# A change to a kernel

A Trainium2 kernel in Tile. Each change is traced through the code before it is run; then its result is given, and at the end why.

## The inputs

From the reference program:

~~~python
D_MODEL = 1024
BATCH = 1
SEQ = 1024
DEPTH = 1
CHUNK = 64
LEFT_CHUNKS = 8
BAND_CHUNKS = LEFT_CHUNKS + 1
BAND = BAND_CHUNKS * CHUNK
N_HEADS = 8
HEAD_DIM = 64
ATTN_WIDTH = N_HEADS * HEAD_DIM
MAX_REL = 128
N_REL = CHUNK + MAX_REL
ATTN_SCALE = 1.0 / math.sqrt(HEAD_DIM)
NEG_INF = -1e30
SSM_WIDTH = 512
SSM_GROUP = 16
SSM_GROUPS = SSM_WIDTH // SSM_GROUP
SSM_STATE = 64
DT_MIN = 0.001
DT_MAX = 0.1
NORM_EPS = 1e-6
IN_COLS = 4 * ATTN_WIDTH + 2 * SSM_WIDTH + 2 * D_MODEL
SPLITS = list(np.cumsum([ATTN_WIDTH, ATTN_WIDTH, ATTN_WIDTH, ATTN_WIDTH, SSM_WIDTH, SSM_WIDTH, D_MODEL])[:])
kernel_name = "hybrid_band_attn_s5_gated_block"
~~~

The reference program's inputs, by name, type and shape:

~~~text
x: float32 [1, 1024, 1024]
norm_gain: float32 [1, 1024]
w_in: float32 [1, 1024, 5120]
rel_bias: float32 [1, 8, 192]
ssm_a_re: float32 [1, 32, 64]
ssm_a_im: float32 [1, 32, 64]
ssm_log_dt: float32 [1, 32]
ssm_b_re: float32 [1, 32, 64, 16]
ssm_b_im: float32 [1, 32, 64, 16]
ssm_c_re: float32 [1, 32, 16, 64]
ssm_c_im: float32 [1, 32, 16, 64]
ssm_d: float32 [1, 512]
w_glu: float32 [1, 512, 1024]
b_glu: float32 [1, 1024]
w_attn_out: float32 [1, 512, 1024]
w_ssm_out: float32 [1, 512, 1024]
gate_bias: float32 [1, 2048]
w_out: float32 [1, 1024, 1024]
final_gain: float32 [1024]
~~~

## The kernel

This version passes the check below.

~~~python
import math
from contextlib import ExitStack
import concourse.bass as bass
import concourse.tile as tile
from concourse import mybir
from concourse._compat import with_exitstack
from concourse.masks import make_identity
F32 = mybir.dt.float32
F32R = mybir.dt.float32r
I32 = mybir.dt.int32
AF = mybir.ActivationFunctionType
ALU = mybir.AluOpType
PSUM = bass.MemoryType.PSUM
DRAM = bass.MemoryType.DRAM
P = 128
L = 1024
D = 1024
KT = D // P
HALF = 512
NH = 8
DH = 64
GC = 16
NS = 64
T8 = 8
NJ = L // T8
NP = 16
MAGIC = 12582912.0
RATE_SSM = 4.0
RATE_ATT = 1.0
ATT_ENG = [None, {mybir.EngineType.PE}, {mybir.EngineType.PE, mybir.EngineType.DVE}, {mybir.EngineType.PE, mybir.EngineType.DVE, mybir.EngineType.Activation}, {mybir.EngineType.PE, mybir.EngineType.Activation}]
FINE = 1
ATTM = 1
YP = 1
LAG = 2
STM = 1
SSMM = 0
SSM_STEPS = [10, 4, 4, 0, 2, 28, 22, 4]
XTB = 2
PL = 1
PL0 = 1
NEWT = 1
NWARM = 8
HPV = 1
PATTERN = "STSTT"
VB = 8
NHOLD = 1
NPM = 3
NPB = 6
NGA = 5
WVP = 0
@with_exitstack
def trunk_kernel(ctx: ExitStack, tc: tile.TileContext, x, x_t, ng, w_m, w_v, bias, a_re, a_im, log_dt,
                 b_re, b_im, c_re, c_im, d_gc, w_glu, b_glu, w_ao, w_so, gate_b, w_out, fg, out):
    nc = tc.nc
    vec, act, pool, pe = nc.vector, nc.scalar, nc.gpsimd, nc.tensor
    const = ctx.enter_context(tc.tile_pool(name="const", bufs=1))
    h16 = ctx.enter_context(tc.tile_pool(name="h16", bufs=4))
    wp = ctx.enter_context(tc.tile_pool(name="wp", bufs=2))
    vp = ctx.enter_context(tc.tile_pool(name="vp", bufs=8))
    zp = ctx.enter_context(tc.tile_pool(name="zp", bufs=4))
    dr = ctx.enter_context(tc.tile_pool(name="dr", bufs=1, space=DRAM))
    ps_m = ctx.enter_context(tc.tile_pool(name="ps_m", bufs=NPM, space=PSUM))
    ps_2 = ctx.enter_context(tc.tile_pool(name="ps_2", bufs=5 - NPM, space=PSUM))
    ps_t = ctx.enter_context(tc.tile_pool(name="ps_t", bufs=2, space=PSUM))
    ps_v = ctx.enter_context(tc.tile_pool(name="ps_v", bufs=1, space=PSUM))
    def pm():
        return ps_m.tile([P, HALF], F32, tag="mm", name="mm")
    def pt():
        return ps_t.tile([P, HALF], F32, tag="pt", name="pt")
    ident = const.tile([P, P], F32, name="ident")
    make_identity(nc, ident)
    ones = const.tile([P, P], F32, name="ones")
    vec.memset(ones, 1.0)
    ng_c = const.tile([P, KT], F32, name="ng_c")
    wps = pt()
    for n in range(NWARM):
        pe.transpose(wps[:, :P], ident, ident)
    warm = const.tile([P, 1], F32, name="warm")
    vec.memset(warm, 0.0)
    act.activation(out=warm, in_=warm, func=AF.Sqrt)
    def tt(o, a, b, op, eng=None):
        (eng or vec).tensor_tensor(out=o, in0=a, in1=b, op=op)
    def ts(o, a, s1, op0, s2=None, op1=None, eng=None):
        if op1 is None:
            (eng or vec).tensor_scalar(out=o, in0=a, scalar1=s1, scalar2=None, op0=op0)
        else:
            (eng or vec).tensor_scalar(out=o, in0=a, scalar1=s1, scalar2=s2, op0=op0, op1=op1)
    def stt(o, a, s, b, op0, op1):
        vec.scalar_tensor_tensor(out=o, in0=a, scalar=s, in1=b, op0=op0, op1=op1)
    MUL, ADD, SUB = ALU.mult, ALU.add, ALU.subtract
    def split_hi(hi, src):
        act.activation(out=hi, in_=src, func=AF.Copy)
    def split_lo(lo, src, hi, eng=None):
        (eng or vec).tensor_tensor(out=lo, in0=src, in1=hi.bitcast(F32), op=SUB)
    def mm3(ps, lh, ll, rh, rl, first, last):
        pe.matmul(ps, lh, rh, start=first, stop=False)
        pe.matmul(ps, lh, rl, start=False, stop=False)
        pe.matmul(ps, ll, rh, start=False, stop=last)
    def rsqrt_mean(pool_, ss, n, eps):
        w = ss.shape[1]
        c = "c" if w <= 4 else "r"
        v, r, u = (pool_.tile([P, 4 if w <= 4 else w], F32, tag=f"rs_{c}{j}", name="rs")[:, :w] for j in range(3))
        ts(v, ss, 1.0 / n, MUL, eps, ADD)
        vec.reciprocal(out=u, in_=v)
        act.activation(out=r, in_=u, func=AF.Sqrt)
        if w == 1:
            stt(u, r, v, r, MUL, MUL)
        else:
            tt(u, r, r, MUL)
            tt(u, u, v, MUL)
        ts(u, u, -0.5, MUL, 1.5, ADD)
        tt(r, r, u, MUL)
        return r
    def w_dma(src):
        def go():
            raw = wp.tile([P, D], F32, tag="w_raw", name="w_raw", bufs=1)
            nc.sync.dma_start(out=raw, in_=src)
            return raw
        return go
    def w_split(raw):
        hi = wp.tile([P, D], F32R, tag="w_hi", name="w_hi")
        lo = wp.tile([P, D], F32R, tag="w_lo", name="w_lo")
        split_hi(hi, raw)
        split_lo(lo, raw, hi)
        return hi.rearrange("p (k m) -> p k m", m=P), lo.rearrange("p (k m) -> p k m", m=P)
    class Stream:
        def __init__(self):
            self.w = None
            self.raw = None
        def start(self, task):
            self.w = task[1](task[0]())
        def run(self, tasks, after=None):
            for n, (_, _, run, ny) in enumerate(tasks):
                nxt = tasks[n + 1] if n + 1 < len(tasks) else after
                w, raw = self.w, None
                if nxt is not None:
                    with tc.high_priority():
                        raw = nxt[0]()
                for i, _ in enumerate(run(w)):
                    if i == max(ny // 2 - 1, 0) and nxt is not None:
                        with tc.high_priority():
                            self.w = nxt[1](raw)
                    yield
    stream = Stream()
    hT = []
    def proj(w, half):
        wh, wl = w
        ps = pm()
        sl = slice(half * HALF, (half + 1) * HALF)
        for k in range(KT):
            q, r = divmod(k, 4)
            mm3(ps, wh[:, k, :], wl[:, k, :], hT[0][q][:, r, sl], hT[1][q][:, r, sl], k == 0, k == KT - 1)
            if k % FINE == FINE - 1 and k < KT - 1:
                yield None
        yield ps
    def proj_task(src, evac):
        def run(w):
            for half in range(2):
                for ps in proj(w, half):
                    if ps is not None:
                        evac(half, ps)
                    yield
        return (w_dma(src), w_split, run, 2 * KT // FINE)
    def drive(main, back, rate):
        acc = 0.0
        for _ in main:
            acc += rate() if callable(rate) else rate
            while acc >= 1.0:
                next(back, None)
                acc -= 1.0
    sp = {}
    def ssm_params(tp, cpool):
        n2 = [P, NP]
        def ct(name, shape=n2):
            return cpool.tile(list(shape), F32, name=name)
        cnt = [0]
        blk = []
        def tmp(shape=n2, dt=F32):
            n = 1
            for z in shape[1:]:
                n *= z
            if not blk or cnt[0] + n > D:
                blk.append(tp.tile([P, D], F32, tag=("uu", "m", "el", "hs")[len(blk)], name="prm"))
                cnt[0] = 0
            v = blk[-1][:, cnt[0]:cnt[0] + n]
            cnt[0] += n
            if len(shape) == 3:
                v = v.rearrange("p (a b) -> p a b", a=shape[1])
            return v if dt == F32 else v.bitcast(dt)
        def exp_(o, xin):
            xc, k, r, p_, k1 = tmp(), tmp(), tmp(), tmp(), tmp()
            e1, e2 = tmp(n2, I32), tmp(n2, I32)
            ts(xc, xin, 173.0, ALU.min, -173.0, ALU.max)
            ts(k, xc, 1.4426950408889634, MUL, MAGIC, ADD)
            ts(k, k, -MAGIC, ADD)
            stt(r, k, -0.693359375, xc, MUL, ADD)
            stt(r, k, 2.12194440e-4, r, MUL, ADD)
            ts(p_, r, 1.0 / 5040.0, MUL)
            for c in (1.0 / 720, 1.0 / 120, 1.0 / 24, 1.0 / 6, 0.5, 1.0):
                stt(p_, p_, c, r, ADD, MUL)
            ts(k1, k, 0.5, MUL, MAGIC, ADD)
            ts(k1, k1, -MAGIC, ADD)
            tt(k, k, k1, SUB)
            ts(k1, k1, 127.0, ADD)
            ts(e1, k1, 8388608.0, MUL)
            ts(k, k, 127.0, ADD)
            ts(e2, k, 8388608.0, MUL)
            stt(o, p_, 1.0, e1.bitcast(F32), ADD, MUL)
            tt(o, o, e2.bitcast(F32), MUL)
        def cmul(orr, oi, ar, ai, br, bi, shape):
            t1, t2 = tmp(shape), tmp(shape)
            tt(t1, ar, br, MUL)
            tt(t2, ai, bi, MUL)
            tt(orr, t1, t2, SUB)
            t3, t4 = tmp(shape), tmp(shape)
            tt(t3, ar, bi, MUL)
            tt(t4, ai, br, MUL)
            tt(oi, t3, t4, ADD)
        lre, lim, ldt = tmp(), tmp(), tmp()
        bre, bim = tmp([P, NP, GC]), tmp([P, NP, GC])
        cre, cim = ct("c_re", [P, NP, GC]), ct("c_im", [P, NP, GC])
        for o, s in ((lre, a_re), (lim, a_im), (ldt, log_dt), (bre, b_re), (bim, b_im), (cre, c_re), (cim, c_im)):
            nc.scalar.dma_start(out=o, in_=s)
        dt, xr, mag, th = tmp(), tmp(), tmp(), tmp()
        exp_(dt, ldt)
        tt(xr, lre, dt, MUL)
        exp_(mag, xr)
        tt(th, lim, dt, MUL)
        k, r, r2, s, c = tmp(), tmp(), tmp(), tmp(), tmp()
        ts(k, th, 0.6366197723675814, MUL, MAGIC, ADD)
        ts(k, k, -MAGIC, ADD)
        stt(r, k, -1.5703125, th, MUL, ADD)
        stt(r, k, -4.8375129699707031e-4, r, MUL, ADD)
        stt(r, k, -7.5495243072509766e-8, r, MUL, ADD)
        stt(r, k, -2.5631600e-12, r, MUL, ADD)
        tt(r2, r, r, MUL)
        ts(s, r2, 2.7557319e-6, MUL)
        for cc in (-1.9841270e-4, 8.3333333e-3, -1.6666667e-1):
            stt(s, s, cc, r2, ADD, MUL)
        stt(s, s, 1.0, r, ADD, MUL)
        ts(c, r2, -2.7557319e-7, MUL)
        for cc in (2.4801587e-5, -1.3888889e-3, 4.1666667e-2, -0.5):
            stt(c, c, cc, r2, ADD, MUL)
        ts(c, c, 1.0, ADD)
        q, b2, sw, nsw, sg = tmp(), tmp(), tmp(), tmp(), tmp()
        ts(q, k, 0.25, MUL, -0.375, ADD)
        ts(q, q, MAGIC, ADD)
        ts(q, q, -MAGIC, ADD)
        stt(q, q, -4.0, k, MUL, ADD)
        ts(b2, q, 2.0, ALU.is_ge)
        stt(sw, b2, -2.0, q, MUL, ADD)
        ts(nsw, sw, -1.0, MUL, 1.0, ADD)
        cs, sn, t1, t2 = tmp(), tmp(), tmp(), tmp()
        tt(t1, s, nsw, MUL)
        tt(t2, c, sw, MUL)
        tt(sn, t1, t2, ADD)
        t3, t4 = tmp(), tmp()
        tt(t3, c, nsw, MUL)
        tt(t4, s, sw, MUL)
        tt(cs, t3, t4, ADD)
        ts(sg, b2, -2.0, MUL, 1.0, ADD)
        tt(sn, sn, sg, MUL)
        tt(sg, sw, b2, SUB)
        tt(sg, sg, sg, MUL)
        ts(sg, sg, -2.0, MUL, 1.0, ADD)
        tt(cs, cs, sg, MUL)
        pwr, pwi = ct("pwr", [P, 9, NP]), ct("pwi", [P, 9, NP])
        vec.memset(pwr[:, 0, :], 1.0)
        vec.memset(pwi[:, 0, :], 0.0)
        tt(pwr[:, 1, :], mag, cs, MUL)
        tt(pwi[:, 1, :], mag, sn, MUL)
        for n in (1, 2, 4):
            sh = [P, n, NP]
            cmul(pwr[:, n + 1:2 * n + 1, :], pwi[:, n + 1:2 * n + 1, :], pwr[:, 1:n + 1, :], pwi[:, 1:n + 1, :],
                 pwr[:, n:n + 1, :].broadcast_to(sh), pwi[:, n:n + 1, :].broadcast_to(sh), sh)
        nr, den, fr, fi = tmp(), tmp(), tmp(), tmp()
        ts(nr, pwr[:, 1, :], -1.0, ADD)
        ni = pwi[:, 1, :]
        tt(t1, lre, lre, MUL)
        tt(t2, lim, lim, MUL)
        tt(den, t1, t2, ADD)
        vec.reciprocal(out=den, in_=den)
        tt(t1, nr, lre, MUL)
        tt(t2, ni, lim, MUL)
        tt(fr, t1, t2, ADD)
        tt(fr, fr, den, MUL)
        tt(t3, ni, lre, MUL)
        tt(t4, nr, lim, MUL)
        tt(fi, t3, t4, SUB)
        tt(fi, fi, den, MUL)
        bbr, bbi = ct("bbr", [P, NP, GC]), ct("bbi", [P, NP, GC])
        sh = [P, NP, GC]
        cmul(bbr, bbi, fr.unsqueeze(2).broadcast_to(sh), fi.unsqueeze(2).broadcast_to(sh), bre, bim, sh)
        m8 = ct("m8")
        tt(m8, mag, mag, MUL)
        tt(m8, m8, m8, MUL)
        tt(m8, m8, m8, MUL)
        mur, mui = ct("mur", [P, 7, NP]), ct("mui", [P, 7, NP])
        def sqr(orr, oi, ar, ai):
            u1, u2, u3 = tmp(), tmp(), tmp()
            tt(u1, ar, ar, MUL)
            tt(u2, ai, ai, MUL)
            stt(u3, ar, 2.0, ai, MUL, MUL)
            g = tmp()
            tt(g, u1, u2, ADD)
            ts(g, g, -1.0, MUL, 2.0, ADD)
            tt(u1, u1, u2, SUB)
            tt(orr, u1, g, MUL)
            tt(oi, u3, g, MUL)
        x1, y1, x2, y2 = tmp(), tmp(), tmp(), tmp()
        sqr(x1, y1, cs, sn)
        sqr(x2, y2, x1, y1)
        sqr(mur[:, 0, :], mui[:, 0, :], x2, y2)
        for n in range(1, 7):
            sqr(mur[:, n, :], mui[:, n, :], mur[:, n - 1, :], mui[:, n - 1, :])
        dsb = ct("dsb", [GC, 2 * NP])
        nc.scalar.dma_start(out=dsb, in_=d_gc)
        ddg = ct("ddg", [GC, 2 * NP, GC])
        sh = [GC, 2 * NP, GC]
        tt(ddg, ident[:GC, :GC].unsqueeze(1).broadcast_to(sh), dsb.unsqueeze(2).broadcast_to(sh), MUL)
        sp.update(cre=cre, cim=cim, pwr=pwr, pwi=pwi, bbr=bbr, bbi=bbi, m8=m8, mur=mur, mui=mui, ddg=ddg)
    u_dr = [dr.tile([T8, P, NJ], F32, name=f"u_dr{b}") for b in range(4)]
    y_dr = [dr.tile([T8, P, NJ], F32, name=f"y_dr{b}") for b in range(4)]
    k_dr = [dr.tile([GC, 8, 2 * T8 - 1, GC], F32, name=f"k_dr{b}") for b in range(4)]
    def steps(n):
        for _ in range(SSM_STEPS[n]):
            yield
    def ssm_batch(b, sb, u_ready):
        pr = slice(4 * b, 4 * b + 4)
        v4 = "p a (t c) -> p a t c"
        def tmp(shape, i):
            z = sb.tile([P, 4 * 9 * GC], F32, tag=f"tmp{i}", name=f"tmp{i}")
            n = 1
            for s in shape[1:]:
                n *= s
            v = z[:, :n]
            if len(shape) == 4:
                return v.rearrange("p (a b c) -> p a b c", a=shape[1], b=shape[2])
            return v.rearrange("p (a b) -> p a b", a=shape[1])
        def cmul(orr, oi, ar, ai, br, bi, shape, conj=False):
            t1, t2 = tmp(shape, 0), tmp(shape, 1)
            tt(t1, ar, br, MUL)
            tt(t2, ai, bi, MUL)
            tt(orr, t1, t2, ADD if conj else SUB)
            t3, t4 = tmp(shape, 0), tmp(shape, 1)
            tt(t3, ai, br, MUL)
            tt(t4, ar, bi, MUL)
            tt(oi, t3, t4, SUB if conj else ADD)
        sh = [P, 4, T8, GC]
        er = sb.tile([P, 4, T8 * GC], F32, tag="er", name="er")
        ei = sb.tile([P, 4, T8 * GC], F32, tag="ei", name="ei")
        lam = [sp[n][:, 0:T8, pr].rearrange("p t g -> p g t").unsqueeze(3).broadcast_to(sh) for n in ("pwr", "pwi")]
        bb = [sp[n][:, pr, :].unsqueeze(2).broadcast_to(sh) for n in ("bbr", "bbi")]
        cmul(er.rearrange(v4, c=GC), ei.rearrange(v4, c=GC), lam[0], lam[1], bb[0], bb[1], sh)
        sh = [P, 4, 9, GC]
        qr = sb.tile([P, 4, 9 * GC], F32, tag="rr", name="qr")
        qi = sb.tile([P, 4, 9 * GC], F32, tag="ri", name="qi")
        lam = [sp[n][:, :, pr].rearrange("p t g -> p g t").unsqueeze(3).broadcast_to(sh) for n in ("pwr", "pwi")]
        cc = [sp[n][:, pr, :].unsqueeze(2).broadcast_to(sh) for n in ("cre", "cim")]
        cmul(qr.rearrange(v4, c=GC), qi.rearrange(v4, c=GC), lam[0], lam[1], cc[0], cc[1], sh)
        yield from steps(0)
        el = sb.tile([P, 4, 2, 2, NS], F32, tag="el", name="el")
        for hp in range(2):
            tp = pt().rearrange("p (a g r s) -> p a g r s", a=2, g=2, r=2)
            for a in range(2):
                for ri_, e in enumerate((er, ei)):
                    pe.transpose(tp[:, a, :, ri_, :], e[:, 2 * hp + a, :], ident)
            act.copy(out=el[:, 2 * hp:2 * hp + 2], in_=tp)
        qs = sb.tile([P, 4, 2, 9 * GC], F32, tag="qs", name="qs")
        bs = sb.tile([P, 4, 2, GC], F32, tag="bs", name="bs")
        for g in range(2):
            src = slice(64 * g, 64 * g + 64)
            act.copy(out=qs[0:64, :, g, :], in_=qr[src])
            act.mul(out=qs[64:128, :, g, :], in_=qi[src], mul=-1.0)
            act.copy(out=bs[0:64, :, g, :], in_=sp["bbr"][src, pr, :])
            act.copy(out=bs[64:128, :, g, :], in_=sp["bbi"][src, pr, :])
        yield from steps(2)
        kt = sb.tile([GC, 8, T8, GC], F32, tag="hs", name="kt")
        for hp in range(2):
            kp = pt()
            for i in range(4):
                a, g = 2 * hp + i // 2, i % 2
                pe.matmul(kp[:GC, i * P:(i + 1) * P], bs[:, a, g, :], qs[:, a, g, 0:P], start=True, stop=True)
            act.copy(out=kt[:, 4 * hp:4 * hp + 4].rearrange("c g t k -> c (g t k)"), in_=kp[:GC])
        tt(kt[:, :, 0, :], kt[:, :, 0, :], sp["ddg"][:, 8 * b:8 * b + 8, :], ADD)
        m = sb.tile([P, 8, T8, GC], F32, tag="m", name="m")
        nc.gpsimd.dma_start(out=k_dr[b][:, :, T8 - 1:, :], in_=kt)
        for r in range(T8):
            nc.gpsimd.dma_start(out=m[r * GC:(r + 1) * GC], in_=k_dr[b][:, :, r:r + T8, :])
        yield from steps(7)
        while not u_ready():
            yield
        uu = sb.tile([P, 8, NJ], F32, tag="uu", name="uu")
        nc.sync.dma_start(out=uu, in_=u_dr[b].rearrange("s (c g) j -> (s c) g j", g=8))
        tr = sb.tile([P, 4, NJ], F32, tag="tr", name="tr")
        ti = sb.tile([P, 4, NJ], F32, tag="ti", name="ti")
        vec.memset(tr[:, :, 0:1], 1.0)
        vec.memset(ti[:, :, 0:1], 0.0)
        for lv in range(7):
            n = 1 << lv
            sh = [P, 4, n]
            cmul(tr[:, :, n:2 * n], ti[:, :, n:2 * n], tr[:, :, 0:n], ti[:, :, 0:n],
                 sp["mur"][:, lv, pr].unsqueeze(2).broadcast_to(sh), sp["mui"][:, lv, pr].unsqueeze(2).broadcast_to(sh), sh)
        yield from steps(1)
        pe2 = [ps_2.tile([P, 4, NJ], F32, tag="s", name="b2") for _ in range(2)]
        for g in range(2):
            for a in range(4):
                pe.matmul(pe2[g][:, a, :], el[:, a, g].rearrange("p r s -> p (r s)"), uu[:, 2 * a + g, :],
                          start=True, stop=True)
        er = sb.tile([P, 4, NJ], F32, tag="er", name="sr")
        ei = sb.tile([P, 4, NJ], F32, tag="ei", name="si")
        for g in range(2):
            d = slice(64 * g, 64 * g + 64)
            act.copy(out=er[d], in_=pe2[g][0:64])
            act.copy(out=ei[d], in_=pe2[g][64:128])
        rr = sb.tile([P, 4, NJ], F32, tag="rr", name="rr")
        ri = sb.tile([P, 4, NJ], F32, tag="ri", name="ri")
        vec.memset(rr[:, :, 0:1], 0.0)
        vec.memset(ri[:, :, 0:1], 0.0)
        n = NJ - 1
        cmul(rr[:, :, 1:], ri[:, :, 1:], er[:, :, :n], ei[:, :, :n], tr[:, :, 1:], ti[:, :, 1:], [P, 4, n], conj=True)
        fr = sb.tile([P, 4, NJ], F32, tag="er", name="fr")
        fi = sb.tile([P, 4, NJ], F32, tag="ei", name="fi")
        for a in range(4):
            m8 = sp["m8"][:, 4 * b + a:4 * b + a + 1].broadcast_to([P, NJ])
            for o, i_ in ((fr, rr), (fi, ri)):
                vec.tensor_tensor_scan(out=o[:, a, :], data0=m8, data1=i_[:, a, :], initial=0.0, op0=MUL, op1=ADD)
        cmul(rr, ri, fr, fi, tr, ti, [P, 4, NJ])
        yield from steps(6)
        hs = sb.tile([P, 4, 2, NJ], F32, tag="hs", name="hs")
        for g in range(2):
            src = slice(64 * g, 64 * g + 64)
            act.copy(out=hs[0:64, :, g, :], in_=rr[src])
            act.copy(out=hs[64:128, :, g, :], in_=ri[src])
        yield from steps(3)
        yt = sb.tile([P, 8, NJ], F32, tag="yt", name="yt")
        for hp in range(2):
            py = pt()
            for i in range(4):
                a, g = 2 * hp + i // 2, i % 2
                o = py[:, i * P:(i + 1) * P]
                pe.matmul(o, m[:, 2 * a + g].rearrange("p t c -> p (t c)"), uu[:, 2 * a + g, :], start=True, stop=False)
                pe.matmul(o, qs[:, a, g, GC:], hs[:, a, g, :], start=False, stop=True)
            act.activation(out=yt[:, 4 * hp:4 * hp + 4, :].rearrange("p g j -> p (g j)"), in_=py, func=AF.Gelu_apprx_tanh)
        nc.sync.dma_start(out=y_dr[b].rearrange("t (c g) j -> (t c) g j", g=8), in_=yt)
        yield from steps(4)
    V, za = [], [None] * 4
    sb_cm = tc.tile_pool(name="ssm", bufs=1, side="right")
    sb = sb_cm.__enter__()
    xp_cm = tc.tile_pool(name="xp", bufs=1, side="right")
    xp = xp_cm.__enter__()
    xt = {}
    def load_x(i):
        a = vp.tile([P, D], F32, tag="v", name="x") if i else xp.tile([P, D], F32, tag="x0", name="x0")
        nc.sync.dma_start(out=a, in_=x[i * P:(i + 1) * P, :])
        xt[i] = a
    xts = {}
    def load_xt(i):
        xts[i] = xp.tile([P, KT, P], F32, tag="xt", name="xt", bufs=XTB)
        nc.sync.dma_start(out=xts[i], in_=x_t[i])
    wv, wv_h, wv_l = [], [], []
    def load_wv(i):
        raw = vp.tile([P, 2, HALF], F32, tag="v", name="wv_raw")
        nc.sync.dma_start(out=raw, in_=w_v[:, 2 * i:2 * i + 2, :])
        wv.append(raw)
    def hi_wv(i):
        if i < 2:
            hi = wp.tile([P, 2, HALF], F32R, tag="w_hi", name="wv_hi")
        else:
            hi = zp.tile([P, 2, HALF], F32R, tag="z", name="wv_hi2")
        split_hi(hi, wv[i])
        wv_h.append(hi)
    def lo_wv(i, eng=None):
        if i < 2:
            lo = wp.tile([P, 2, HALF], F32R, tag="w_lo", name="wv_lo")
        else:
            lo = zp.tile([P, 2, HALF], F32R, tag="z", name="wv_lo2")
        split_lo(lo, wv[i], wv_h[i], eng)
        wv_l.append(lo)
    for j in range(2):
        hT.append([h16.tile([P, 4, L], F32R, tag="h16", name=f"hT{j}{q}") for q in range(2)])
    last_norm, last_sq = [None], [None]
    def squares(tiles):
        ss = xp.tile([P, 4], F32, tag="ss", name="ss")
        for j, i in enumerate(tiles):
            a = xt.pop(i)
            last_sq[0] = act.activation(out=a, in_=a, func=AF.Square, accum_out=ss[:, j:j + 1])
        return ss
    def factors(ss, n):
        inv = rsqrt_mean(xp, ss[:, :n], D, 1e-6)
        dg = xp.tile([P, 2, P], F32, tag="dg", name="dg")
        bc = pt()
        for j in range(n):
            ts(dg[:, j, :], ident, inv[:, j:j + 1], MUL)
        pe.matmul(bc[:, :n * P], ones, dg[:, :n, :].rearrange("p a b -> p (a b)"), start=True, stop=True)
        return bc
    def factors_t(i):
        sq = xp.tile([P, KT, P], F32, tag="x0", name="sq")
        bc = pt()
        for q in range(2):
            act.activation(out=sq[:, 4 * q:4 * q + 4, :], in_=xts[i][:, 4 * q:4 * q + 4, :], func=AF.Square)
            for k in range(4 * q, 4 * q + 4):
                pe.matmul(bc[:, :P], ones, sq[:, k, :], start=k == 0, stop=k == KT - 1)
        gain(i, 0)
        gain(i, 1)
        return rsqrt_mean(xp, bc[:, :P], D, 1e-6)
    def gain(i, q):
        xg = xts[i][:, 4 * q:4 * q + 4, :]
        tt(xg, xg, ng_c[:, 4 * q:4 * q + 4].unsqueeze(2).broadcast_to([P, 4, P]), MUL, pool)
    def scale(i, q, bc, gained):
        xg = xts[i][:, 4 * q:4 * q + 4, :]
        if gained:
            last_norm[0] = vec.tensor_tensor(out=xg, in0=xg, in1=bc.unsqueeze(1).broadcast_to([P, 4, P]), op=MUL)
        else:
            for k in range(4):
                stt(xg[:, k, :], xg[:, k, :], ng_c[:, 4 * q + k:4 * q + k + 1], bc, MUL, MUL)
        return xg
    def hi_h(i, q, xg):
        split_hi(hT[0][q][:, :, i * P:(i + 1) * P], xg)
    def lo_h(i, q, xg):
        sl = slice(i * P, (i + 1) * P)
        split_lo(hT[1][q][:, :, sl], xg, hT[0][q][:, :, sl])
    def norm_x(tiles):
        ss = squares(tiles)
        for i in tiles:
            gain(i, 0)
            gain(i, 1)
        bc = factors(ss, len(tiles))
        for j, i in enumerate(tiles):
            for q in range(2):
                xg = scale(i, q, bc[:, j * P:(j + 1) * P], True)
                hi_h(i, q, xg)
                lo_h(i, q, xg)
    def v_tile(i):
        ps = pm()
        sl = slice(i * P, (i + 1) * P)
        for k in range(KT):
            q, r = divmod(k, 4)
            mm3(ps, hT[0][q][:, r, sl], hT[1][q][:, r, sl], wv_h[k // 2][:, k % 2, :], wv_l[k // 2][:, k % 2, :],
                k == 0, k == KT - 1)
            yield
        vt = vp.tile([P, NH, 2, DH], F32R, tag="v", name="vt")
        pv = ps.rearrange("p (h d) -> p h d", h=NH)
        split_hi(vt[:, :, 0, :], pv)
        split_lo(vt[:, :, 1, :], pv, vt[:, :, 0, :])
        V.append(vt)
        yield
    def z_task(dst, i, src):
        def evac(half, ps):
            if half == 0:
                dst[i] = zp.tile([P, L], F32, tag="z", name="z")
            act.activation(out=dst[i][:, half * HALF:(half + 1) * HALF], in_=ps, func=AF.Silu)
        return proj_task(src, evac)
    u_done = [False] * 4
    def u_task(b):
        box = {}
        def evac(half, ps):
            if half == 0:
                box["us"] = sb.tile([P, T8, NJ], F32, tag="yt", name="us")
            us = box["us"]
            act.copy(out=us[:, :, half * 64:half * 64 + 64],
                     in_=ps.rearrange("c (j s) -> c s j", s=T8)[:, ::-1, :])
            if half == 1:
                nc.sync.dma_start(out=u_dr[b].rearrange("s p j -> p s j"), in_=us)
                u_done[b] = True
        return proj_task(w_m[b], evac)
    def ssm_all():
        yield from steps(5)
        zero = sb.tile([GC, 8, T8 - 1, GC], F32, tag="hs", name="zero")
        pool.memset(zero, 0.0)
        with tc.issue_after(last_sq[0].ins):
            for b in range(4):
                nc.scalar.dma_start(out=k_dr[b][:, :, 0:T8 - 1, :], in_=zero)
        for b in range(4):
            yield from ssm_batch(b, sb, lambda: u_done[b])
    qk_pools = [None, None]
    pairs = {}
    qk_done = set()
    def qk_tasks(p):
        hs = pairs[p] = [{}, {}]
        def evac_q(half, ps):
            if half == 0:
                bp = qk_pools[p % 2]
                ql = bp.tile([P, L], F32R, tag="blk", name="ql")
                for e in range(2):
                    hs[e]["ql"] = ql
                    hs[e]["qq"] = bp.tile([P, L], F32R, tag="blk", name="qq")
                    hs[e]["k2"] = bp.tile([P, L], F32R, tag="blk", name="k2")
            sl = slice(half * HALF, (half + 1) * HALF)
            for e in range(2):
                own, oth = slice(64 * e, 64 * e + 64), slice(64 - 64 * e, 128 - 64 * e)
                qq, ql = hs[e]["qq"], hs[e]["ql"]
                act.activation(out=qq[own, sl], in_=ps[own], func=AF.Copy, scale=0.125)
                act.activation(out=qq[oth, sl], in_=ps[own], func=AF.Copy, scale=0.125)
                stt(ql[own, sl], ps[own], 0.125, qq[own, sl].bitcast(F32), MUL, SUB)
        def evac_k(half, ps):
            sl = slice(half * HALF, (half + 1) * HALF)
            for e in range(2):
                own, oth = slice(64 * e, 64 * e + 64), slice(64 - 64 * e, 128 - 64 * e)
                k2 = hs[e]["k2"]
                act.activation(out=k2[own, sl], in_=ps[own], func=AF.Copy)
                tt(k2[oth, sl], ps[own], k2[own, sl].bitcast(F32), SUB)
            if half == 1:
                qk_done.add(p)
        return [proj_task(w_m[8 + 2 * p], evac_q), proj_task(w_m[9 + 2 * p], evac_k)]
    nc.scalar.dma_start(out=ng_c, in_=ng)
    u_tasks = [u_task(b) for b in range(4)]
    back = None
    ET = mybir.EngineType
    load_xt(0)
    load_wv(0)
    load_wv(1)
    load_xt(1)
    load_wv(2)
    load_wv(3)
    load_x(2)
    load_x(3)
    load_xt(2)
    load_xt(3)
    with tc.manual_schedule(engines={ET.PE, ET.DVE, ET.Activation, ET.Pool}) if STM else ExitStack():
        bc = factors_t(0)
        hi_wv(0)
        lo_wv(0)
        xg = [scale(0, 0, bc, True)]
        hi_h(0, 0, xg[0])
        xg.append(scale(0, 1, bc, True))
        hi_wv(1)
        lo_h(0, 0, xg[0])
        hi_h(0, 1, xg[1])
        lo_h(0, 1, xg[1])
        lo_wv(1)
        v0 = v_tile(0)
        for _ in range(4):
            next(v0)
        bc = factors_t(1)
        hi_wv(2)
        lo_wv(2)
        next(v0)
        next(v0)
        hi_wv(3)
        lo_wv(3)
        next(v0)
        next(v0)
        for q in range(2):
            xg = scale(1, q, bc, True)
            hi_h(1, q, xg)
            lo_h(1, q, xg)
        for _ in v0:
            pass
    norm_x([2, 3])
    for i in range(1, KT):
        if i == 1:
            load_x(4)
            load_x(5)
            load_xt(4)
            load_xt(5)
            norm_x([4, 5])
            for t in (6, 7):
                load_x(t)
                load_xt(t)
            norm_x([6, 7])
            xp_cm.__exit__(None, None, None)
            with tc.issue_after(last_norm[0].ins), tc.issue_after(last_sq[0].ins):
                ssm_params(sb, sb)
            back = ssm_all()
        for n, _ in enumerate(v_tile(i)):
            if n == 0 and i == KT - 1:
                first_raw = u_tasks[0][0]()
                stream.w = u_tasks[0][1](first_raw)
            if i >= VB and n % 4 == 3:
                next(back, None)
    z_tasks = [z_task(za, m, w_m[4 + m]) for m in range(4)]
    qk0_cm = tc.tile_pool(name="blk0", bufs=5)
    qk_pools[0] = qk0_cm.__enter__()
    zs_dr = [dr.tile([P, L], F32, name=f"zs_dr{m}") for m in range(4)]
    def zs_task(m):
        box = {}
        def evac(half, ps):
            if half == 0:
                box["z"] = qk_pools[0].tile([P, L], F32, tag="blk", name="zst")
            z = box["z"]
            act.activation(out=z[:, half * HALF:(half + 1) * HALF], in_=ps, func=AF.Silu)
            if half == 1:
                nc.sync.dma_start(out=zs_dr[m], in_=z)
        return proj_task(w_m[16 + m], evac)
    tasks = u_tasks + z_tasks + [zs_task(m) for m in range(4)] + qk_tasks(0)
    nxt = qk_tasks(1)
    with tc.manual_schedule(engines=ATT_ENG[SSMM]) if SSMM else ExitStack():
        drive(stream.run(tasks, nxt[0]), back, RATE_SSM * FINE / 4)
        for _ in back:
            pass
    sb_cm.__exit__(None, None, None)
    qk1_cm = tc.tile_pool(name="blk1", reuse_waits="tile", bufs=5)
    qk_pools[1] = qk1_cm.__enter__()
    at_cm = tc.tile_pool(name="at", reuse_waits="tile", bufs=2)
    at = at_cm.__enter__()
    def load_bias(h):
        bt = at.tile([P, 640], F32, tag="bias", name="bias")
        nc.sync.dma_start(out=bt, in_=bias[h])
        pool.memset(bt[0:64, 576:640], -1e30)
        pool.memset(bt[64:128, 0:64], -1e30)
        return bt
    def scores(h, i, bt, probs):
        hd = pairs[h // 2][h % 2]
        e = h % 2
        own = slice(64 * e, 64 * e + 64)
        nk = min(i, 4) + 1
        w, k0 = nk * P, (i - nk + 1) * P
        qsl = slice(i * P, (i + 1) * P)
        nb, cw = (2, w // 2) if nk == 5 else (1, w)
        pr = at.tile([P, 640], F32, tag="p", name="p", bufs=NPB)
        mx = at.tile([P, 2], F32, tag="mx", name="mx", bufs=4)
        sm = at.tile([P, 1], F32, tag="sm", name="sm", bufs=4)
        for c in range(nb):
            ps = ps_2.tile([P, HALF], F32, tag="s", name="s")[:, :cw]
            ksl = slice(k0 + c * cw, k0 + (c + 1) * cw)
            pe.matmul(ps, hd["qq"][:, qsl], hd["k2"][:, ksl], start=True, stop=False)
            pe.matmul(ps, hd["ql"][own, qsl], hd["k2"][own, ksl], start=False, stop=True)
            vec.tensor_tensor_reduce(out=pr[:, c * cw:(c + 1) * cw], in0=ps,
                                     in1=bt[:, 640 - w + c * cw:640 - w + (c + 1) * cw],
                                     scale=1.0, scalar=-3.0e38, op0=ADD, op1=ALU.max, accum_out=mx[:, c:c + 1])
        if nb == 2:
            ts(mx[:, 0:1], mx[:, 0:1], mx[:, 1:2], ALU.max, -1.0, MUL)
        else:
            ts(mx[:, 0:1], mx[:, 0:1], -1.0, MUL)
        act.activation(out=pr[:, :w], in_=pr[:, :w], func=AF.Exp, bias=mx[:, 0:1], accum_out=sm)
        vec.reciprocal(out=sm, in_=sm)
        pool.tensor_scalar(out=pr[:, :w], in0=pr[:, :w], scalar1=sm, scalar2=1.0, op0=MUL, op1=MUL)
        probs[h, i] = pr
    last_turn, last_act = [None], [None]
    class Values:
        def __init__(self):
            self.turned = []
        def turn(self, h, i, blocks, first, last):
            if first:
                self.po = ps_v.tile([P, HALF], F32, tag="pv", name="pv")
            tp = pt()
            n = 0
            for kt_, qs_ in blocks:
                for q in qs_:
                    k = kt_ - max(q - 4, 0)
                    last_turn[0] = pe.transpose(tp[:, n:n + P], probs[h, q][:, k * P:(k + 1) * P], ident).ins
                    n += P
            th = at.tile([P, HALF], F32R, tag="th", name="th", bufs=PL + 1)
            tl = at.tile([P, HALF], F32R, tag="tl", name="tl", bufs=PL + 1)
            with tc.high_priority(HPV):
                split_hi(th[:, :n], tp[:, :n])
                split_lo(tl[:, :n], tp[:, :n], th[:, :n])
            self.turned.append((h, i, blocks, self.po, first, last, th, tl))
        def prod(self):
            h, i, blocks, po, first, last, th, tl = self.turned.pop(0)
            c0 = 0
            for n, (kt_, qs_) in enumerate(blocks):
                w = len(qs_) * P
                o = po[:, (qs_[0] % 4) * P:(qs_[0] % 4) * P + w]
                lhs = V[kt_][:, h].rearrange("p r d -> p (r d)")
                cs = slice(c0, c0 + w)
                c0 += w
                pe.matmul(o, lhs, th[:, cs], start=first and n == 0, stop=False)
                pe.matmul(o, lhs, tl[:, cs], start=False, stop=last and n == len(blocks) - 1)
            if last:
                own = slice(64 * (h % 2), 64 * (h % 2) + 64)
                z = za[h // 2]
                sl = slice((i // 4) * HALF, (i // 4 + 1) * HALF)
                y = at.tile([P, HALF], F32, tag="y", name="y", bufs=1)
                last_act[0] = act.copy(out=y[own], in_=po[64:128]).ins
                tt(y[own], po[0:64], y[own], ADD)
                tt(z[own, sl], z[own, sl], y[own], MUL, pool if YP else vec)
    gb = const.tile([P, 2 * KT], F32, name="gb")
    nc.scalar.dma_start(out=gb, in_=gate_b)
    bg = const.tile([P, KT], F32, name="bg")
    nc.scalar.dma_start(out=bg, in_=b_glu)
    mg = [None] * KT
    def ga_task(m, bp):
        def evac(half, ps):
            if half == 0:
                mg[m] = bp().tile([P, L], F32, tag="blk", name="mg")
            o = mg[m][:, half * HALF:(half + 1) * HALF]
            act.activation(out=o, in_=ps, func=AF.Identity, bias=gb[:, m:m + 1])
        return proj_task(w_m[20 + m], evac)
    ga = [ga_task(m, lambda: qk_pools[0]) for m in range(5)] + [ga_task(m, lambda: qk_pools[1]) for m in range(5, KT)]
    probs = {}
    bts = {}
    def turns(i):
        if i == 0:
            return [[(0, [0, 1]), (1, [1])]]
        if i == 2:
            return [[(0, [2, 3]), (1, [2, 3])], [(2, [2, 3]), (3, [3])]]
        return [[(i - 3, [i, i + 1]), (i - 2, [i, i + 1])], [(i - 1, [i, i + 1]), (i, [i, i + 1])],
                [(i - 4, [i]), (i + 1, [i + 1])]]
    def attention():
        vals = Values()
        def score(u):
            for q in range(2):
                h, i = u // 4, 2 * (u % 4) + q
                if h not in bts:
                    bts[h] = load_bias(h)
                scores(h, i, bts[h], probs)
                yield
        def value(u):
            h, i = u // 4, 2 * (u % 4)
            gr = turns(i)
            for n, g in enumerate(gr):
                vals.turn(h, i, g, i % 4 == 0 and n == 0, i % 4 == 2 and n == len(gr) - 1)
                yield
            for q in range(2):
                del probs[h, i + q]
        for u in range(4 * NH + LAG):
            sc = score(u) if u < 4 * NH else iter(())
            va = value(u - LAG) if u >= LAG else iter(())
            while u < 4 * NH and u // 8 not in qk_done:
                yield
            for c in PATTERN:
                if c == "S":
                    if next(sc, sc) is not sc:
                        yield
                else:
                    if next(va, va) is not va:
                        yield
                    if len(vals.turned) > PL - 1 + (c == "T" and PL0):
                        vals.prod()
                        yield
            for _ in va:
                assert False
            for _ in sc:
                assert False
        while vals.turned:
            vals.prod()
            yield
    att = attention()
    tasks = nxt
    man = tc.manual_schedule(engines=ATT_ENG[ATTM]) if ATTM else ExitStack()
    with man:
        for p in range(4):
            nxt = qk_tasks(p + 2) if p < 2 else ga[:NGA] if p < 3 else ga[NGA:NGA + 1] + [None]
            units = 52 + (-14 if p == 0 else 14 if p == 3 else 0) * LAG / 2
            drive(stream.run(tasks, nxt[0]), att, RATE_ATT * units / (len(tasks) * 2 * KT / FINE))
            tasks = nxt
        for _ in att:
            pass
    at_cm.__exit__(None, None, None)
    rest_cm = tc.tile_pool(name="rest", reuse_waits="tile", bufs=2)
    rest = rest_cm.__enter__()
    def split_y(raws):
        hs, ls = [], []
        for r in raws:
            hi = vp.tile([P, L], F32R, tag="v", name="y_hi")
            lo = vp.tile([P, L], F32R, tag="v", name="y_lo")
            split_hi(hi, r)
            split_lo(lo, r, hi)
            hs.append(hi)
            ls.append(lo)
        return hs, ls
    def o_dma(src):
        def go():
            raw = rest.tile([P, HALF], F32, tag="o_raw", name="o_raw")
            nc.sync.dma_start(out=raw, in_=src)
            return raw
        return go
    def o_split(raw):
        hi = rest.tile([P, HALF], F32R, tag="o_hi", name="o_hi")
        lo = rest.tile([P, HALF], F32R, tag="o_lo", name="o_lo")
        split_hi(hi, raw)
        split_lo(lo, raw, hi)
        return hi.rearrange("p (k m) -> p k m", m=P), lo.rearrange("p (k m) -> p k m", m=P)
    def o_task(src, y, evac):
        def run(w):
            yh, yl = y
            for half in range(2):
                ps = pm()
                sl = slice(half * HALF, (half + 1) * HALF)
                for k in range(4):
                    mm3(ps, w[0][:, k, :], w[1][:, k, :], yh[k][:, sl], yl[k][:, sl], k == 0, k == 3)
                evac(half, ps)
                yield
        return (o_dma(src), o_split, run, 2)
    def a_task(m, y):
        def evac(half, ps):
            sl = slice(half * HALF, (half + 1) * HALF)
            with tc.issue_after(last_act[0]):
                act.activation(out=mg[m][:, sl], in_=mg[m][:, sl], func=AF.Sigmoid)
            tt(mg[m][:, sl], ps, mg[m][:, sl], MUL)
        return o_task(w_ao[m], y, evac)
    def gs_tasks(m, y):
        sgs = {}
        def evac_g(half, ps):
            sgs[half] = rest.tile([P, HALF], F32, tag="sg", name="sg", bufs=6)
            act.activation(out=sgs[half], in_=ps, func=AF.Sigmoid, bias=gb[:, KT + m:KT + m + 1])
        def evac(half, ps):
            sl = slice(half * HALF, (half + 1) * HALF)
            tt(sgs[half], ps, sgs[half], MUL)
            tt(mg[m][:, sl], mg[m][:, sl], sgs[half], ADD)
        return [proj_task(w_m[28 + m], evac_g), o_task(w_so[m], y, evac)]
    ya, ys = [[], []], [[], []]
    zs = [None] * 4
    yg = [[], []]
    def glu_tasks(m):
        sgs = {}
        def evac_b(half, ps):
            sgs[half] = rest.tile([P, HALF], F32, tag="sg", name="sg", bufs=6)
            act.activation(out=sgs[half], in_=ps, func=AF.Sigmoid, bias=bg[:, 4 + m:5 + m])
        def evac_a(half, ps):
            sl = slice(half * HALF, (half + 1) * HALF)
            if half == 0:
                zs[m] = zp.tile([P, L], F32, tag="z", name="zs")
                nc.sync.dma_start(out=zs[m], in_=zs_dr[m])
            stt(sgs[half], ps, bg[:, m:m + 1], sgs[half], ADD, MUL)
            tt(zs[m][:, sl], zs[m][:, sl], sgs[half], MUL)
        return [o_task(w_glu[4 + m], yg, evac_b), o_task(w_glu[m], yg, evac_a)]
    gs = [gs_tasks(m, ys) for m in range(KT)]
    glu = [t for m in range(4) for t in glu_tasks(m)]
    seq = ga[NGA:] + [a_task(m, ya) for m in range(KT)] + [gs[0][0]]
    tail = [gs[1][0]]
    for m in range(KT):
        tail.append(gs[m][1])
        if m + 2 < KT:
            tail.append(gs[m + 2][0])
    hs, ls = split_y(za)
    ya[0].extend(hs)
    ya[1].extend(ls)
    gen = stream.run(seq, glu[0])
    for _ in range(4 * KT // FINE):
        if NHOLD:
            with tc.issue_after(last_turn[0]):
                next(gen)
        else:
            next(gen)
    for _ in gen:
        pass
    for b in range(4):
        yr = rest.tile([P, T8, NJ], F32, tag="yr", name="yr")
        nc.sync.dma_start(out=yr, in_=y_dr[b].rearrange("t p j -> p t j"))
        src = yr.rearrange("c t j -> c j t")
        hi = vp.tile([P, L], F32R, tag="v", name="g_hi")
        lo = vp.tile([P, L], F32R, tag="v", name="g_lo")
        v3 = "c (j t) -> c j t"
        split_hi(hi.rearrange(v3, t=T8), src)
        split_lo(lo.rearrange(v3, t=T8), src, hi.rearrange(v3, t=T8))
        yg[0].append(hi)
        yg[1].append(lo)
    for _ in stream.run(glu, tail[0]):
        pass
    hs, ls = split_y(zs)
    ys[0].extend(hs)
    ys[1].extend(ls)
    wo_h, wo_l = [None] * KT, [None] * KT
    big = []
    def load_wo(k):
        raw = rest.tile([P, D], F32, tag="yr", name="wo_raw")
        nc.sync.dma_start(out=raw, in_=w_out[k * P:(k + 1) * P, :])
        if k < 2:
            hi, lo = (zp.tile([P, D], F32R, tag="z", name="wo_z") for _ in range(2))
        elif k < 3:
            hi, lo = (qk_pools[1].tile([P, D], F32R, tag="blk", name="wo_b") for _ in range(2))
        else:
            if not big:
                big.extend(h16.tile([P, 4, D], F32R, tag="h16", name="wo_h") for _ in range(4))
            j = k - 3
            hi, lo = big[j // 4][:, j % 4, :], big[2 + j // 4][:, j % 4, :]
        split_hi(hi, raw)
        split_lo(lo, raw, hi)
        wo_h[k], wo_l[k] = hi, lo
    for n, _ in enumerate(stream.run(tail)):
        if n in (20, 26, 32):
            load_wo((n - 20) // 6)
        if n == 4 * 7 + 2 * 6 - 1:
            for k in range(3, KT):
                load_wo(k)
    rest_cm.__exit__(None, None, None)
    with tc.tile_pool(name="fin", reuse_waits="tile", bufs=2) as fin:
        fg_b = fin.tile([P, D], F32, name="fg_b", bufs=1)
        nc.scalar.dma_start(out=fg_b, in_=fg.partition_broadcast(P))
        for i in range(KT):
            sl = slice(i * P, (i + 1) * P)
            xi = fin.tile([P, D], F32, tag="x", name="x")
            nc.sync.dma_start(out=xi, in_=x[sl, :])
            mh = wp.tile([P, KT, P], F32R, tag="w_hi", name="mh")
            ml = wp.tile([P, KT, P], F32R, tag="w_lo", name="ml")
            for k in range(KT):
                split_hi(mh[:, k, :], mg[k][:, sl])
                split_lo(ml[:, k, :], mg[k][:, sl], mh[:, k, :])
            o = fin.tile([P, D], F32, tag="o", name="o")
            ss = fin.tile([P, 2], F32, tag="ss", name="ss")
            def add_x(n, ps):
                cs = slice(n * HALF, (n + 1) * HALF)
                tt(xi[:, cs], ps, xi[:, cs], ADD)
                act.activation(out=o[:, cs], in_=xi[:, cs], func=AF.Square, accum_out=ss[:, n:n + 1])
            pss = [pm(), pm()]
            if i == 0:
                for k in range(KT):
                    for n in range(2):
                        cs = slice(n * HALF, (n + 1) * HALF)
                        mm3(pss[n], mh[:, k, :], ml[:, k, :], wo_h[k][:, cs], wo_l[k][:, cs], k == 0, k == KT - 1)
                for n in range(2):
                    add_x(n, pss[n])
            else:
                for n in range(2):
                    cs = slice(n * HALF, (n + 1) * HALF)
                    for k in range(KT):
                        mm3(pss[n], mh[:, k, :], ml[:, k, :], wo_h[k][:, cs], wo_l[k][:, cs], k == 0, k == KT - 1)
                    add_x(n, pss[n])
            tt(ss[:, 0:1], ss[:, 0:1], ss[:, 1:2], ADD)
            inv = rsqrt_mean(fin, ss[:, 0:1], D, 1e-6)
            for n in range(2):
                cs = slice(n * HALF, (n + 1) * HALF)
                stt(o[:, cs], xi[:, cs], inv, fg_b[:, cs], MUL, MUL)
                (nc.sync, nc.scalar)[n].dma_start(out=out[sl, cs], in_=o[:, cs])
    qk1_cm.__exit__(None, None, None)
    qk0_cm.__exit__(None, None, None)
_INS = ["x", "x_t", "ng", "w_m", "w_v", "bias", "a_re", "a_im", "log_dt", "b_re", "b_im", "c_re", "c_im", "d_gc",
        "w_glu", "b_glu", "w_ao", "w_so", "gate_b", "w_out", "fg"]
def _layout(inp):
    import numpy as np
    g = {k: np.asarray(v) for k, v in inp.items()}
    w_in = g["w_in"][0]
    mt = lambda w: np.ascontiguousarray(
        w.reshape(w.shape[0] // P, P, w.shape[1] // P, P).transpose(2, 1, 0, 3).reshape(w.shape[1] // P, P, -1))
    wt = mt(w_in)
    perm = np.arange(P).reshape(8, GC).T.ravel()
    wt[16:20] = wt.reshape(40, P, KT, P)[16:20][..., perm].reshape(4, P, D)
    glu = g["w_glu"][0].reshape(4, P, -1)[:, perm].reshape(HALF, -1)
    order = ([16, 17, 18, 19] + [12, 13, 14, 15] + [0, 4, 1, 5, 2, 6, 3, 7] + [20, 21, 22, 23]
             + list(range(24, 40)))
    idx = np.clip(512 + np.arange(P)[:, None] - np.arange(640)[None, :], -63, 128) + 63
    st = lambda a: np.ascontiguousarray(
        a.reshape(NP, 2, NS, -1).transpose(1, 2, 0, 3).reshape(P, NP, -1))
    ldt = np.broadcast_to(g["ssm_log_dt"][0][:, None], (2 * NP, NS))
    colsp = lambda v: np.ascontiguousarray(v.reshape(-1, P).T)
    return {
        "x": np.ascontiguousarray(g["x"][0]),
        "x_t": np.ascontiguousarray(g["x"][0].reshape(KT, P, KT, P).transpose(0, 3, 2, 1)),
        "ng": colsp(g["norm_gain"][0]),
        "w_m": np.ascontiguousarray(wt[order]),
        "w_v": np.ascontiguousarray(w_in[:, 1024:1536].reshape(KT, P, HALF).transpose(1, 0, 2)),
        "bias": np.ascontiguousarray(g["rel_bias"][0][:, idx]),
        "a_re": st(g["ssm_a_re"][0])[:, :, 0].copy(),
        "a_im": st(g["ssm_a_im"][0])[:, :, 0].copy(),
        "log_dt": st(ldt)[:, :, 0].copy(),
        "b_re": st(g["ssm_b_re"][0]),
        "b_im": st(g["ssm_b_im"][0]),
        "c_re": st(g["ssm_c_re"][0].transpose(0, 2, 1)),
        "c_im": st(g["ssm_c_im"][0].transpose(0, 2, 1)),
        "d_gc": np.ascontiguousarray(g["ssm_d"][0].reshape(2 * NP, GC).T),
        "w_glu": mt(glu),
        "b_glu": colsp(g["b_glu"][0]),
        "w_ao": mt(g["w_attn_out"][0]),
        "w_so": mt(g["w_ssm_out"][0]),
        "gate_b": colsp(g["gate_bias"][0]),
        "w_out": g["w_out"][0],
        "fg": g["final_gain"],
    }
def kernel(**inputs):
    import concourse.bacc as _bacc
    import concourse.tile as _tile
    from concourse import mybir as _mybir
    from concourse.bass_utils import run_bass_kernel_spmd as _run
    lay = _layout(inputs)
    nc = _bacc.Bacc("TRN2", target_bir_lowering=False, num_devices=1)
    arrays, args = {}, []
    for name in _INS:
        a = lay[name]
        arrays[f"in_{name}_dram"] = a
        args.append(nc.dram_tensor(f"in_{name}_dram", a.shape, _mybir.dt.from_np(a.dtype), kind="ExternalInput").ap())
    args.append(nc.dram_tensor("out_0_dram", (L, D), F32, kind="ExternalOutput").ap())
    with _tile.TileContext(nc, schedule_with_timeline_sim=True) as tc:
        trunk_kernel(tc, *args)
    r = _run(nc, [arrays], core_ids=[0])
    return r.results[0]["out_0_dram"].reshape(1, L, D)
~~~

## The check

Each version is built for the chip and then run in the instruction-level simulator with its race detector on. The run must end, and the outputs must be finite and agree with the reference within bounds. A version can fail by a data race, a semaphore race, a deadlock, NaN or inf, wrong values, a read of memory that it has not written, or a refusal by the build. The simulator fills memory that was never written with NaN and refuses most reads of bytes that still belong to an earlier tile. Tile gives a tile its slot at its first write; tiles of one tag take their slots in the order in which the code first writes them, while other ready work may be reordered; a deadlock over slots is found when the kernel is built. The race detector takes semaphore waits and drains, with what follows from them, as order. Queue order serves between TensorE's matmuls and transposes, except in the row-tile case below; on another engine it does not order a compute instruction's write after an earlier compute instruction's read, whatever the distance. It also counts as data races, when nothing orders them, two engines on one PSUM bank and 32-partition quadrant, reads included; two matmuls from different row tiles of one tiling mode into one bank and quadrant; and two Pool instructions in which different Q7 cores both read or both write the same 16 partitions, the cores being counted from each operand's start partition. A wait on an engine's compute instruction covers its earlier compute instructions. Most reads of SBUF or PSUM bytes last written under another tensor's name are refused, padding included.

## Change 1, to the kernel above

~~~diff
--- before.py
+++ after.py
@@ -39,7 +39,7 @@
 PL = 1
 PL0 = 1
 NEWT = 1
-NWARM = 8
+NWARM = 30
 HPV = 1
 PATTERN = "STSTT"
 VB = 8
@@ -494,16 +494,23 @@
             ts(dg[:, j, :], ident, inv[:, j:j + 1], MUL)
         pe.matmul(bc[:, :n * P], ones, dg[:, :n, :].rearrange("p a b -> p (a b)"), start=True, stop=True)
         return bc
-    def factors_t(i):
-        sq = xp.tile([P, KT, P], F32, tag="x0", name="sq")
-        bc = pt()
+    def turn_x(i, inv):
+        xn = xp.tile([P, D], F32, tag="x0", name="xn")
+        ts(xn, firsts[i], inv, MUL)
+        tps = []
         for q in range(2):
-            act.activation(out=sq[:, 4 * q:4 * q + 4, :], in_=xts[i][:, 4 * q:4 * q + 4, :], func=AF.Square)
-            for k in range(4 * q, 4 * q + 4):
-                pe.matmul(bc[:, :P], ones, sq[:, k, :], start=k == 0, stop=k == KT - 1)
-        gain(i, 0)
-        gain(i, 1)
-        return rsqrt_mean(xp, bc[:, :P], D, 1e-6)
+            tp = pt().rearrange("p (k t) -> p k t", k=4)
+            for r in range(4):
+                pe.transpose(tp[:, r, :], xn[:, (4 * q + r) * P:(4 * q + r + 1) * P], ident)
+            tps.append(tp)
+        return tps
+    def hi_t(i, q, tp):
+        for r in range(4):
+            act.activation(out=hT[0][q][:, r, i * P:(i + 1) * P], in_=tp[:, r, :], func=AF.Copy, scale=ng_c[:, 4 * q + r:4 * q + r + 1])
+    def lo_t(i, q, tp):
+        sl = slice(i * P, (i + 1) * P)
+        for r in range(4):
+            stt(hT[1][q][:, r, sl], tp[:, r, :], ng_c[:, 4 * q + r:4 * q + r + 1], hT[0][q][:, r, sl].bitcast(F32), MUL, SUB)
     def gain(i, q):
         xg = xts[i][:, 4 * q:4 * q + 4, :]
         tt(xg, xg, ng_c[:, 4 * q:4 * q + 4].unsqueeze(2).broadcast_to([P, 4, P]), MUL, pool)
@@ -607,10 +614,19 @@
     u_tasks = [u_task(b) for b in range(4)]
     back = None
     ET = mybir.EngineType
-    load_xt(0)
+    firsts = []
+    def load_first(i):
+        firsts.append(vp.tile([P, D], F32, tag="v", name="x"))
+        nc.sync.dma_start(out=firsts[i], in_=x[i * P:(i + 1) * P, :])
+    def sq_first(i):
+        ss = xp.tile([P, 4], F32, tag="ss", name="ss")
+        sq = xp.tile([P, KT, P], F32, tag="xt", name="sq", bufs=XTB)
+        act.activation(out=sq.rearrange("p k t -> p (k t)"), in_=firsts[i], func=AF.Square, accum_out=ss[:, 0:1])
+        return ss
+    load_first(0)
     load_wv(0)
     load_wv(1)
-    load_xt(1)
+    load_first(1)
     load_wv(2)
     load_wv(3)
     load_x(2)
@@ -618,33 +634,31 @@
     load_xt(2)
     load_xt(3)
     with tc.manual_schedule(engines={ET.PE, ET.DVE, ET.Activation, ET.Pool}) if STM else ExitStack():
-        bc = factors_t(0)
+        inv = rsqrt_mean(xp, sq_first(0)[:, 0:1], D, 1e-6)
         hi_wv(0)
+        tp = turn_x(0, inv)
         lo_wv(0)
-        xg = [scale(0, 0, bc, True)]
-        hi_h(0, 0, xg[0])
-        xg.append(scale(0, 1, bc, True))
+        hi_t(0, 0, tp[0])
+        lo_t(0, 0, tp[0])
         hi_wv(1)
-        lo_h(0, 0, xg[0])
-        hi_h(0, 1, xg[1])
-        lo_h(0, 1, xg[1])
         lo_wv(1)
-        v0 = v_tile(0)
-        for _ in range(4):
-            next(v0)
-        bc = factors_t(1)
+        hi_t(0, 1, tp[1])
+        lo_t(0, 1, tp[1])
         hi_wv(2)
         lo_wv(2)
-        next(v0)
-        next(v0)
+        ss = sq_first(1)
         hi_wv(3)
+        inv = rsqrt_mean(xp, ss[:, 0:1], D, 1e-6)
+        v0 = v_tile(0)
+        for _ in range(6):
+            next(v0)
+        tp = turn_x(1, inv)
         lo_wv(3)
         next(v0)
         next(v0)
         for q in range(2):
-            xg = scale(1, q, bc, True)
-            hi_h(1, q, xg)
-            lo_h(1, q, xg)
+            hi_t(1, q, tp[q])
+            lo_t(1, q, tp[q])
         for _ in v0:
             pass
     norm_x([2, 3])
~~~

### Trace

1. The diff, hunk by hunk.
 - `NWARM` goes 8 → 30: more transposes of `ident` into `wps[:, :P]`, one `pt` bank.
 - `factors_t` goes. `turn_x` adds an `xp` tile of tag "x0" (one slot), two `pt` tiles and eight transposes. `hi_t` and `lo_t` read PSUM and write `hT[0]` and `hT[1]`.
 - `load_xt(0)` and `load_xt(1)` become `load_first(0)` and `load_first(1)`, tag "v" of `vp` (8 slots). `sq_first` adds tiles of tags "ss" (one slot) and "xt" (`XTB` = 2 slots) in `xp`.
 - The manual block is rewritten around these for token tiles 0 and 1. `norm_x([2, 3])` still follows it.

2. Warm-up. `for n in range(NWARM): pe.transpose(wps[:, :P], ident, ident)` runs 30 trips (n = 0, 15, 29 alike), all on TensorE, into the same 128 columns of one bank. TensorE writes land in issue order, and nothing reads `wps`. Only time changes.

3. Tag "v". First writes in code order: first 0, wv0, wv1, first 1, wv2, wv3, x2, x3. That is exactly 8 tiles for 8 slots. The ninth is `vt` of `v_tile(0)`. Does it find a slot? `firsts[0]` is last read by `ts(xn, firsts[i], inv, MUL)` in `turn_x(0, inv)`, which the block places before `v_tile(0)`. On its own terms this tag closes. The later x4 to x7 and vt1 to vt7 reuse the slots of first 1, the wv tiles and the x tiles, whose readers are all earlier in the code.

4. Tag "pt". `turn_x(0)` takes both slots of `ps_t` once `wps` and any predecessor are released. `turn_x(1)` takes them again after `hi_t`/`lo_t` on `tp[0]` and `tp[1]` of tile 0, which come earlier in code. Each group of four transposes fills 4 × 128 = 512 fp32, one 2 KiB bank. ACT and DVE read the same bank in turn, with `lo_t` depending on `hi_t` through `hT[0]`, so that pair is ordered. This closes.

5. Operands. `hi_t` gives an ACT Copy a `[P, 1]` scale, `ng_c[:, 4q+r]`. The Trainium skill's ScalarE page states that scale may be a per-partition pointer operand and gives the affine form generally. `lo_t` is a DVE op with one PSUM tensor, one SBUF tensor and an SBUF scalar, so within the one-PSUM-input limit. `ng_c` is written by the ACT-queue DMA issued before the block. `rsqrt_mean` with w = 1 takes the branch `stt(u, r, v, r, MUL, MUL)` with a `[P, 1]` scalar. No illegal operand appears.

6. Arithmetic. `xn` is the token-major tile scaled by `inv` per token. Transposing columns `(4q+r)*P` onwards gives feature-major rows for k = 4q + r. The gain for that k is `ng_c[:, k]`. For q = 0, r = 0 this is k = 0, and for q = 1, r = 3 it is k = 7. High and low parts are consistent with the rest of `hT`. The values would be right.

7. Tag "xt". Before, the first writes were xt0, xt1, xt2, xt3, ..., with xt0 and xt1 freed inside the manual block. Now the calls before the block are `load_xt(2)` and `load_xt(3)`, each writing `xts[i]` by `nc.sync.dma_start(out=xts[i], in_=x_t[i])`. Inside the block comes `sq = xp.tile([P, KT, P], F32, tag="xt", name="sq", bufs=XTB)`, written by the Square of `sq_first(0)`. The order of first writes is therefore xt2, xt3, sq(0), sq(1), xt4, xt5, xt6, xt7. With two slots, xt2 and xt3 take both. sq(0) can only be first written after xt2 or xt3 is released.

8. When is xt2 or xt3 released? Their readers are `gain`, `scale`, `hi_h` and `lo_h` in `norm_x([2, 3])`, which the code writes after the whole block. The release depends on all accessors, so it needs `scale(2, ...)` at least. Can the scheduler hoist `norm_x([2, 3])` ahead of `sq_first(0)`, since other ready work may be reordered?

9. Test of the hoist through tag "ss". `ss` is one slot in `xp` (`bufs=1`). First writes in code order: `ss` of `sq_first(0)`, `ss` of `sq_first(1)`, then `ss` of `squares([2, 3])`. The write of the first `ss` is the `accum_out=ss[:, 0:1]` of the very Square instruction that writes `sq(0)`. So `squares` for tiles 2 and 3 cannot make its first write until `sq_first(0)` and `sq_first(1)` have run and their `ss` tiles are free.

10. Following the chain. `scale(2, ...)` multiplies by `bc`, from `factors(ss, 2)`, from `rsqrt_mean` over that third `ss`. So releasing xt2 needs `squares([2, 3])`, which needs `sq_first(0)` done, which needs a slot of "xt", which needs xt2 or xt3 released. xt3 is no way out: its `scale` uses the same `bc`. The cycle has no branch through free memory.

11. Could sq(0) get its slot before the loads of xt2 and xt3? Tiles of one tag are first written in code order, and the two `load_xt` calls stand ahead of the block in the code. xt2 and xt3 also have nothing to wait for: both "xt" slots are free at that point, and these are plain SP-queue loads. The order is fixed against sq(0).

12. Does anything in the cycle depend on `manual_schedule`? The block holds PE, DVE, ACT and Pool to code order inside it, which puts `sq_first(0)` first on ACT there; every reader of xt2 stands outside the block. That makes the rest of ACT's block work wait behind its first block instruction, but step 9 shows the cycle stands even with the outside work free to move forward.

13. Remaining place: tag "x0" with xn(0) and xn(1). xn(0) is read by eight transposes before `turn_x(1)` is reached. This closes, though none of it is reached. Space: the xt tiles keep their size and count, "x0" keeps 4 KiB, and "v" tiles keep their 4 KiB in 8 slots, so there is no growth.

14. Weighing. The warm-up count, the "v" and "pt" slots, the operands and the arithmetic all close. The certain fault is the slot cycle: `sq(0)` is third in line for two "xt" slots held by xt2 and xt3, whose release depends on a third `ss` that stands behind `sq_first(0)`. It holds on every schedule and is met when the build allocates slots, before any value or race can appear. The forecast is a deadlock found at build.

Verdict before the run: it deadlocks (chance of passing: 3 in 100).

### Result

The version deadlocked.

~~~text
DeadlockException: Deadlock detected!
Tile tr_1496 (needed by I-1498, InstMemset from kernel.py::397) is waiting for a slot of tag 'tr' (without tag= or offset=, a tile's tag is its name) of pool 'ssm' (bufs=1); all of that tag's slots are held by tr_1099.
Tile ti_1497 (needed by I-1499, InstMemset from kernel.py::398) is waiting for a slot of tag 'ti' (without tag= or offset=, a tile's tag is its name) of pool 'ssm' (bufs=1); all of that tag's slots are held by ti_1100.
Tile sq_172 (needed by I-173, InstActivation from kernel.py::624) is waiting for a slot of tag 'xt' of pool 'xp' (bufs=2); all of that tag's slots are held by xt_165, xt_167.
Tile w_raw_845 (needed by I-846, InstDMACopy from kernel.py::117) is waiting for a slot of tag 'w_raw' (without tag= or offset=, a tile's tag is its name) of pool 'wp' (bufs=1); all of that tag's slots are held by w_raw_808.
If the tiles on a line above must be live at the same time, raise bufs= for their tag or give some of them another tag.
  line 1079, in kernel: with _tile.TileContext(nc, schedule_with_timeline_sim=True) as tc:
~~~

## Trying a fix

Steps 7 to 10 found this fault: the message's sq_172, needed by I-173 at kernel.py::624, is the Square output of the first sq_first, and xt_165 and xt_167 are xt2 and xt3 in both slots of "xt". The tr, ti and w_raw lines are likely stalls behind it. Tag "x0" gives the scratch a slot outside the cycle.

~~~diff
--- before.py
+++ after.py
@@ -621,5 +621,5 @@
     def sq_first(i):
         ss = xp.tile([P, 4], F32, tag="ss", name="ss")
-        sq = xp.tile([P, KT, P], F32, tag="xt", name="sq", bufs=XTB)
+        sq = xp.tile([P, KT, P], F32, tag="x0", name="sq")
         act.activation(out=sq.rearrange("p k t -> p (k t)"), in_=firsts[i], func=AF.Square, accum_out=ss[:, 0:1])
         return ss
~~~

Tag "x0" now sees sq(0), xn(0), sq(1), xn(1), all 4 KiB in one slot. Each earlier tile ends before the next first write: the Square has no reader of sq, and the transposes of xn(0) stand before sq_first(1). "xt" holds only loads, and space does not grow. The remaining risk is what the deadlock hid: the ACT Copy with a pointer scale, the shared PSUM banks of hi_t and lo_t, and the later slot order. Chance of passing: 87 in 100.

The patched version passed the check.

The run confirms that moving `sq` to tag "x0" cures the fault: the build, the race detector and the values passed in the simulator, and the patched version was not run on a chip. The change is kept. The second Square now waits for the transposes of xn(0), because sq(1) takes the slot of xn(0). Where the block keeps ScalarE to code order this adds no wait, since `hi_t(0, 1, tp[1])` stands ahead of `sq_first(1)` and reads the last of those transposes. The code shows no other place to mend.

## Why change 1 failed

The deciding rule is the check's own: tiles of one tag are first written in code order, so a later tile cannot get a slot where every slot of the tag is held by an earlier tile whose release depends on the later tile's own writer. Before the change, `factors_t` kept its `sq` in tag "x0", and the readers of xt0 and xt1 stood in the block ahead of `norm_x([2, 3])`, so "xt" never waited on work behind itself.

On a chip. The build stops while the instructions are being ordered, so no program exists and nothing reaches a chip.

The trace in hindsight. Step 7 decided it, and steps 8 to 10 closed the circle through `ss`. The reason in step 4 is too narrow: through `hT[0]`, `lo_t` of one `r` waits for `hi_t` of the same `r`, while `hi_t` of a later `r` reads the same bank on ScalarE; that pair is kept apart by Tile, which serializes two engines on one bank of a tensor.

Step 12 leans on the effect of `manual_schedule`, whose body is not printed; the cycle of step 10 does not need it. The result settles the doubt of step 8 whether reordering could free a slot: it could not. The failing version never ran the values of step 6 or the PSUM order of step 4. The patched version ran both, with `hi_t`, `lo_t` and the pointer scale of step 5 unchanged, and passed. No second fault showed.

To carry over. When a change gives a new scratch tile an existing tag, list that tag's first writes in code order against its `bufs`, and, where no slot is free for the scratch tile, check that at least one earlier holder can be released without waiting for the scratch tile's own writer, directly or through other tags such as a one-slot "ss".
